# Vector engine's attention-head schedule in the first sequence: placement of the later adaLN modulation units among softmax maxima, mixing, RoPE and head variance

A Trainium2 kernel in raw Bass, reviewed for correctness before it was run.

## The reference

~~~python
import math
import jax, jax.numpy as jnp
from jax import lax
import numpy as np
D_MODEL = 1024
BATCH = 1
SEQ = 256
DEPTH = 1
DEC_BATCH = 1
DEC_SEQ = 512
PAST_LEN = 128
POOL_WINDOWS = (2, 4, 8, 16)
N_POOL_GROUPS = 4
POOL_GROUP_DIM = D_MODEL // 8
POOL_DIM = N_POOL_GROUPS * POOL_GROUP_DIM
N_ATT_HEADS = 8
ATT_HEAD_DIM = D_MODEL // (2 * N_ATT_HEADS)
ATT_V_DIM = 2 * ATT_HEAD_DIM
ATT_DIM = N_ATT_HEADS * ATT_V_DIM
QKV_DIM = 3 * ATT_DIM
IN_DIM = POOL_DIM + QKV_DIM
ROPE_THETA = 10000.0
Q_BLOCK = 128
N_BRANCHES = 2
PEER_HEADS = 8
PEER_KEYS = 128
PEER_EXPERTS = PEER_KEYS * PEER_KEYS
PEER_TOPK = 16
PEER_KEY_DIM = 128
PEER_HALF = PEER_KEY_DIM // 2
TOKEN_CHUNK = 128
NORM_EPS = 1e-6
kernel_name = "hybrid_pool_diffattn_peer_encoder"
def _rmsnorm(x, g):
    xf = x.astype(jnp.float32)
    y = xf * lax.rsqrt(jnp.mean(xf * xf, axis=-1, keepdims=True) + NORM_EPS)
    return (y * g.astype(jnp.float32)).astype(x.dtype)
def _rope_tables(S, dtype):
    inv_freq = 1.0 / (ROPE_THETA ** (jnp.arange(0, ATT_HEAD_DIM, 2, dtype=jnp.float32) / ATT_HEAD_DIM))
    ang = jnp.arange(S, dtype=jnp.float32)[:, None] * inv_freq[None, :]
    ang = jnp.concatenate([ang, ang], axis=-1)[:, None, :]
    return jnp.cos(ang).astype(dtype), jnp.sin(ang).astype(dtype)
def _apply_rope(t, cos, sin):
    t1, t2 = jnp.split(t, 2, axis=-1)
    return t * cos + jnp.concatenate([-t2, t1], axis=-1) * sin
def _multiscale_pool(p, pool_w, pool_scale):
    B, S, _ = p.shape
    pg = p.reshape(B, S, N_POOL_GROUPS, POOL_GROUP_DIM)
    csum = jnp.cumsum(pg.astype(jnp.float32), axis=1)
    csum = jnp.concatenate([jnp.zeros_like(csum[:, :1]), csum], axis=1)
    pos = jnp.arange(S, dtype=jnp.int32)[None, :]
    win = jnp.asarray(POOL_WINDOWS, dtype=jnp.int32)[:, None]
    lo = jnp.clip(pos - win // 2, 0, S)
    hi = jnp.clip(pos + win - win // 2, 0, S)
    gidx = jnp.arange(N_POOL_GROUPS, dtype=jnp.int32)[:, None]
    wsum = csum[:, hi, gidx] - csum[:, lo, gidx]
    cnt = (hi - lo).astype(jnp.float32)[None, :, :, None]
    mean = jnp.transpose(wsum / cnt, (0, 2, 1, 3)).astype(p.dtype)
    mixed = jnp.einsum('bsgc,gce->bsge', mean - pg, pool_w)
    return mixed.reshape(B, S, POOL_DIM) * pool_scale
def _diff_attention(qkv, cos, sin, lam, g_sub, lam_init):
    B, S, _ = qkv.shape
    q, k, v = jnp.split(qkv, 3, axis=-1)
    q = _apply_rope(q.reshape(B, S, 2 * N_ATT_HEADS, ATT_HEAD_DIM), cos, sin)
    k = _apply_rope(k.reshape(B, S, 2 * N_ATT_HEADS, ATT_HEAD_DIM), cos, sin)
    v = v.reshape(B, S, N_ATT_HEADS, ATT_V_DIM)
    nb = S // Q_BLOCK
    qb = jnp.transpose(q.reshape(B, nb, Q_BLOCK, 2 * N_ATT_HEADS, ATT_HEAD_DIM), (1, 0, 2, 3, 4))
    scale = ATT_HEAD_DIM ** -0.5
    def block(q_blk):
        s = jnp.einsum('bqhd,bkhd->bhqk', q_blk, k).astype(jnp.float32) * scale
        pr = jax.nn.softmax(s, axis=-1).reshape(B, N_ATT_HEADS, 2, Q_BLOCK, S)
        a = pr[:, :, 0] - lam * pr[:, :, 1]
        return jnp.einsum('bhqk,bkhe->bqhe', a.astype(v.dtype), v)
    o = lax.map(block, qb)
    o = jnp.transpose(o, (1, 0, 2, 3, 4)).reshape(B, S, N_ATT_HEADS, ATT_V_DIM)
    o = _rmsnorm(o, g_sub) * (1.0 - lam_init)
    return o.reshape(B, S, ATT_DIM)
def _peer(h, w_q, keys, u_tab, v_tab):
    B, S, D = h.shape
    hc = h.reshape(-1, TOKEN_CHUNK, D)
    def chunk(xc):
        q = (xc @ w_q).reshape(TOKEN_CHUNK, PEER_HEADS, 2, PEER_HALF)
        s = jnp.einsum('thpd,hpnd->thpn', q, keys).astype(jnp.float32)
        top_s, top_i = lax.top_k(s, PEER_TOPK)
        cand = top_s[:, :, 0, :, None] + top_s[:, :, 1, None, :]
        best_s, best_j = lax.top_k(cand.reshape(TOKEN_CHUNK, PEER_HEADS, PEER_TOPK * PEER_TOPK), PEER_TOPK)
        i1 = jnp.take_along_axis(top_i[:, :, 0], best_j // PEER_TOPK, axis=-1)
        i2 = jnp.take_along_axis(top_i[:, :, 1], best_j % PEER_TOPK, axis=-1)
        expert = i1 * PEER_KEYS + i2
        g = jax.nn.softmax(best_s, axis=-1)
        u = jnp.take(u_tab, expert, axis=0)
        act = jax.nn.gelu(jnp.einsum('thkd,td->thk', u, xc).astype(jnp.float32), approximate=False) * g
        vv = jnp.take(v_tab, expert, axis=0)
        return jnp.einsum('thk,thkd->td', act.astype(vv.dtype), vv)
    return lax.map(chunk, hc).reshape(B, S, D)
def _trunk(x, c, w_ada, b_ada, g_norm1, w_in, pool_w, pool_scale, w_pool_out,
           lam_q1, lam_k1, lam_q2, lam_k2, g_sub, w_att_out, w_gate, b_gate, w_out,
           g_norm2, w_peer_q, peer_keys, peer_u, peer_v, g_final):
    B, S, D = x.shape
    cos, sin = _rope_tables(S, x.dtype)
    for l in range(DEPTH):
        lam_init = 0.8 - 0.6 * math.exp(-0.3 * l)
        mod = jax.nn.silu(c) @ w_ada[l] + b_ada[l]
        sh1, sc1, gt1, sh2, sc2, gt2 = [m[:, None, :] for m in jnp.split(mod, 6, axis=-1)]
        h = _rmsnorm(x, g_norm1[l]) * (1 + sc1) + sh1
        proj = h @ w_in[l]
        y_pool = _multiscale_pool(proj[..., :POOL_DIM], pool_w[l], pool_scale[l]) @ w_pool_out[l]
        lam = (jnp.exp(jnp.sum(lam_q1[l].astype(jnp.float32) * lam_k1[l].astype(jnp.float32)))
               - jnp.exp(jnp.sum(lam_q2[l].astype(jnp.float32) * lam_k2[l].astype(jnp.float32)))
               + lam_init)
        y_att = _diff_attention(proj[..., POOL_DIM:], cos, sin, lam, g_sub[l], lam_init) @ w_att_out[l]
        gates = jax.nn.sigmoid(h @ w_gate[l] + b_gate[l])
        g_pool, g_att = jnp.split(gates, N_BRANCHES, axis=-1)
        x = x + gt1 * ((g_pool * y_pool + g_att * y_att) @ w_out[l])
        h2 = _rmsnorm(x, g_norm2[l]) * (1 + sc2) + sh2
        x = x + gt2 * _peer(h2, w_peer_q[l], peer_keys[l], peer_u[l], peer_v[l])
    return _rmsnorm(x, g_final)
def setup_inputs(seed: int = 0) -> dict:
    key = jax.random.key(seed)
    ks = jax.random.split(key, 32)
    f32 = jnp.float32
    nrm = lambda k, shape, s: jax.random.normal(k, shape, dtype=f32) * s
    L, D = DEPTH, D_MODEL
    return {
        "x_prompt": nrm(ks[0], (BATCH, SEQ, D), 1.0),
        "x_sample": nrm(ks[1], (DEC_BATCH, DEC_SEQ, D), 1.0),
        "c_prompt": nrm(ks[2], (BATCH, D), 1.0),
        "c_sample": nrm(ks[3], (DEC_BATCH, D), 1.0),
        "w_ada": nrm(ks[4], (L, D, 6 * D), D ** -0.5),
        "b_ada": nrm(ks[5], (L, 6 * D), 0.02),
        "g_norm1": 1.0 + nrm(ks[6], (L, D), 0.02),
        "w_in": nrm(ks[7], (L, D, IN_DIM), D ** -0.5),
        "pool_w": nrm(ks[8], (L, N_POOL_GROUPS, POOL_GROUP_DIM, POOL_GROUP_DIM), POOL_GROUP_DIM ** -0.5),
        "pool_scale": 1.0 + nrm(ks[9], (L, POOL_DIM), 0.1),
        "w_pool_out": nrm(ks[10], (L, POOL_DIM, D), POOL_DIM ** -0.5),
        "lam_q1": nrm(ks[11], (L, ATT_HEAD_DIM), 0.1),
        "lam_k1": nrm(ks[12], (L, ATT_HEAD_DIM), 0.1),
        "lam_q2": nrm(ks[13], (L, ATT_HEAD_DIM), 0.1),
        "lam_k2": nrm(ks[14], (L, ATT_HEAD_DIM), 0.1),
        "g_sub": 1.0 + nrm(ks[15], (L, ATT_V_DIM), 0.02),
        "w_att_out": nrm(ks[16], (L, ATT_DIM, D), ATT_DIM ** -0.5),
        "w_gate": nrm(ks[17], (L, D, N_BRANCHES * D), D ** -0.5),
        "b_gate": nrm(ks[18], (L, N_BRANCHES * D), 0.02),
        "w_out": nrm(ks[19], (L, D, D), D ** -0.5),
        "g_norm2": 1.0 + nrm(ks[20], (L, D), 0.02),
        "w_peer_q": nrm(ks[21], (L, D, PEER_HEADS * PEER_KEY_DIM), D ** -0.5),
        "peer_keys": nrm(ks[22], (L, PEER_HEADS, 2, PEER_KEYS, PEER_HALF), PEER_HALF ** -0.5),
        "peer_u": nrm(ks[23], (L, PEER_EXPERTS, D), D ** -0.5),
        "peer_v": nrm(ks[24], (L, PEER_EXPERTS, D), PEER_HEADS ** -0.5),
        "g_final": 1.0 + nrm(ks[25], (D,), 0.02),
    }
def reference(x_prompt, x_sample, c_prompt, c_sample, w_ada, b_ada, g_norm1, w_in, pool_w,
              pool_scale, w_pool_out, lam_q1, lam_k1, lam_q2, lam_k2, g_sub, w_att_out,
              w_gate, b_gate, w_out, g_norm2, w_peer_q, peer_keys, peer_u, peer_v, g_final):
    y_prompt = _trunk(x_prompt, c_prompt, w_ada, b_ada, g_norm1, w_in, pool_w, pool_scale,
                      w_pool_out, lam_q1, lam_k1, lam_q2, lam_k2, g_sub, w_att_out, w_gate,
                      b_gate, w_out, g_norm2, w_peer_q, peer_keys, peer_u, peer_v, g_final)
    y_sample = _trunk(x_sample, c_sample, w_ada, b_ada, g_norm1, w_in, pool_w, pool_scale,
                      w_pool_out, lam_q1, lam_k1, lam_q2, lam_k2, g_sub, w_att_out, w_gate,
                      b_gate, w_out, g_norm2, w_peer_q, peer_keys, peer_u, peer_v, g_final)
    return (y_prompt, y_sample)
_drawn_inputs = setup_inputs
def setup_inputs(seed=0):
    import zlib
    import numpy as np
    out = dict(_drawn_inputs(seed))
    spreads = {}
    factors = {'g_norm1': 3.728,
     'lam_k1': 3.525,
     'lam_q2': 3.7,
     'lam_k2': 4.762,
     'g_sub': 15.879,
     'b_gate': 7.79,
     'g_norm2': 9.541,
     'g_final': 7.405}
    for name, (base, spread) in spreads.items():
        noise = np.random.default_rng([zlib.crc32(name.encode()), seed]).standard_normal(out[name].shape)
        drawn = base * np.exp(spread * noise) if base else spread * noise
        out[name] = __import__('jax').numpy.asarray(drawn.astype(out[name].dtype))
    for name, factor in factors.items():
        out[name] = (out[name] * factor).astype(out[name].dtype)
    return out
~~~

## The kernel before

This version passed the check below.

Parts that the change does not touch are left out, as marked.

~~~python
from contextlib import ExitStack
import numpy as np
import concourse.bass as bass
from concourse import mybir
F32 = mybir.dt.float32
F32R = mybir.dt.float32r
U32 = mybir.dt.uint32
ALU = mybir.AluOpType
ACT = mybir.ActivationFunctionType
AX = mybir.AxisListType
P = 128
D = 1024
KC = D // P
HEADS = 8
HALF = 64
TOPK = 16
SEQS = (256, 512)
SMAX = max(SEQS)
EPS = 1e-6
LAM_INIT = 0.2
WINDOWS = (2, 4, 8, 16)
PAD = 8
LROW = SMAX + 2 * PAD
STAGE = 64
PHASES = ((0, 1), (2, 3, 4))
GATHERED = 5
WIDTH = tuple(P * len(b) for b in PHASES)
Q_FIRST = (0, 4)
GROUP = (0, 0, 1, 1, 1, 1)
FIRST_STEPS = WIDTH[0] // 4
STEPS = 5 * P // 4
EARLY = 8
LAG = 2
TILE = KC * P
UNIT = 4 * TILE
UNITS_ADA = 12
ADA_FIRST = 4
ADA_RING = 2
UNITS_GROUP = 21
SPLIT_TILES = 4 + 3 * HEADS + 2 * KC
Z_SEARCHES = 3 * (KC // 2 - 1) + 1
ARENA = 26240
NEG = -3.0e38
C_ID, C_ONE, C_ROT, C_IOTA, C_EDGE, C_N = 0, 128, 256, 384, 512, 512 + 4 * 16
# ... lines 45 to 49 left out
def build(nc, consts, params, rope, keys, pool_w, g_final, x_t, weights, c_rows, table, rows_in, outs):
    with ExitStack() as ctx:
        def sb(name, shape, dt=F32):
            return ctx.enter_context(nc.sbuf_tensor(name, shape, dt))
        def sem(name):
            return ctx.enter_context(nc.semaphore(name))
        def scratch(name, *shape):
            return nc.dram_tensor(name, shape, F32, kind="Internal").ap()
# ... lines 58 to 82 left out
        def trunk_sb(name, shape, dt=F32):
            return trunk_memory.enter_context(nc.sbuf_tensor(name, shape, dt))
# ... lines 85 to 144 left out
        h_a, h_b = (h_memory.enter_context(nc.sbuf_tensor(n, [P, 2, KC, w], F32R))
# ... lines 146 to 152 left out
        rows = whole(staged[:])[:, 0:4 * 2 * D].rearrange("p (r n) -> p r n", r=4)
        late = whole(staged[:])[:, 4 * 2 * D:4 * 2 * D + 2 * D].rearrange("p (x n) -> p x n", x=2)
        f_gf, f_gt2 = late[:, 0, :], (whole(hot1[:]), late[:, 1, :])
        x_tok, g_acc = whole(hot2[:]), whole(hot2g[:])
        expert = sel_t[:, 0, P:2 * P].bitcast(U32)
# ... lines 158 to 160 left out
        ps = ctx.enter_context(nc.psum_tensor("ps", [P, 8, 512], F32))
# ... lines 162 to 223 left out
        def unit_landed(eng, u):
            eng.wait_ge(unit_in[u % 2], 16 * (u // 2 + 1))
        def load_scores(eng, early, s):
            u = s if early else s + 16
            after(eng, score_free, u)
            eng.dma_start(score_in[:].rearrange("p a n -> p (a n)"),
                          score_dram[bass.ds(u, 1)].rearrange("a p n -> (a p) n")
                          ).then_inc(score_loaded[0 if early else 1], 16)
        zbanks = ((0, 2, 1, 3), (7, 4, 5, 6))
        ubase = [ADA_RING + g * UNITS_GROUP for g in range(2)]
# ... lines 234 to 403 left out
        def _(pe):
            mm = nc.tensor.matmul
            pe.wait_ge(consts_in, 32)
            for g, S in enumerate(SEQS):
                B = S // P
# ... lines 409 to 452 left out
                def sum_head(m):
                    pe.wait_ge(o_squared, m + 1)
                    after(pe, o_var, m)
                    mm(ps[:, 6, 0:S], ones, sq[:, 0, 0:S], start=True, stop=True).then_inc(o_summed, 1)
                def head(h, par_, do_proj, do_att):
                    hg = 8 * g + h
                    q0 = qbase[g] + (h - 1) * B
# ... lines 460 to 498 left out
                    def rotate(x, i):
# ... lines 500 to 504 left out
                        mm(ps[:, 2, 0:S], rot, qkraw[:, i, 0:S], start=True, stop=True).then_inc(rotated[x], 1)
                    if do_att:
                        scores(0)
                    if do_proj:
                        project("q", 0, 0, copied["v"], hg, part=(0, 0.75))
                    else:
# ... lines 511 to 514 left out
                        gate_part(0, 0, (4, 8))
                    if do_att:
                        if not isinstance(h, int) or h >= 2:
                            sum_head(hg - 2)
# ... lines 519 to 523 left out
                    else:
# ... lines 525 to 528 left out
                        gate_part(0, 1, (4, 8))
                    if do_att:
                        if B > 2:
                            scores(2)
# ... lines 533 to 537 left out
                    else:
                        pe.wait_ge(mix_copied, 4 * g + 4)
                        gate_part(1, 0, (0, 8))
                    if do_att and B > 2:
                        scores(3)
                        turn(2)
                    if do_proj:
                        rotate("k", 1)
                        if B > 2:
                            project("v", 2, 0, part=(1 / B, 3 / B))
                    if do_att and B > 2:
                        turn(3)
                    if do_proj:
                        project("v", 2, 0, part=(1 - 1 / B, 1))
                    if do_att:
                        pe.wait_ge(turned_copied, q0 + B)
                        pe.wait_ge(copied["v"], hg)
# ... lines 555 to 716 left out
        def _(act):
            A = nc.scalar.activation
# ... lines 719 to 723 left out
            for g, S in enumerate(SEQS):
                B = S // P
# ... lines 726 to 760 left out
                def root_variance(x):
                    half = ovar[:, x * HEADS // 2:(x + 1) * HEADS // 2, 0:S]
                    act.wait_ge(o_var, 8 * g + (x + 1) * HEADS // 2)
                    A(half, half, ACT.Sqrt).then_inc(o_rstd, 1)
                def head(h, par_, do_proj, do_att):
                    hg = 8 * g + h
                    q0 = qbase[g] + (h - 1) * B
# ... lines 768 to 802 left out
                    if not do_proj:
                        split_weights(2, b + 10, 0)
                    elif do_att:
                        split_next(h, par_, 2)
                    if do_att:
                        expo(0)
                        if not do_proj:
# ... lines 810 to 816 left out
                    else:
                        mix_out(2)
                        mix_out(3)
                    if do_att:
                        turned_out(1)
                        if B > 2:
# ... lines 823 to 828 left out
                    else:
                        act.wait_ge(gate_done, 2 * KC * g + 2)
                        split_weights(1, b + 10, 1)
                    if do_att:
                        for j in range(2, B):
                            turned_out(j)
# ... lines 835 to 838 left out
                    else:
                        root_variance(0)
                    if do_att:
                        act.wait_ge(pv_done, hg)
                        after(act, o_summed, hg - 1)
# ... lines 844 to 1036 left out
            with act.Fori(1, 7) as i:
                body(0, i)
            body(0, 7, prep=2)
            for stage in range(1, 4):
                c = 8 * stage
                Q = 2 * stage + 2
                body(0, c, stage, Q, opens=True, takes=True)
                with act.Fori(c + 1, c + 4) as i:
                    body(0, i, stage, Q)
                body(0, c + 4, stage, Q + 1, opens=True)
                with act.Fori(c + 5, c + 7) as i:
                    body(0, i, stage, Q + 1)
                body(0, c + 7, stage, Q + 1, prep=stage + 2, last=stage == 3)
            body(1, 0, first=True)
            body(1, 1)
            norm_y(2, small[:, 0:2], small[:, 4:6])
            with act.Fori(2, 31) as i:
                body(1, i)
            body(1, 31, last=True)
            gelu(1, 2 * P - 1, 3)
            split_coef(1, 2 * P - 1, 3)
            split_v(2 * P - 1, 32, 1, -1)
            gathered(P - 1, 3)
            for x, j in enumerate((3, 0, 1, 2)):
                act.wait_ge(y_ready, 2 + x)
                last = A(f_x1b[:, j, :], f_yb[:, j, :] if j < 3 else g_acc, ACT.Square, accum_out=small[:, j:j + 1])
            last.then_inc(y_squared, 1)
            act.wait_ge(y_var, 2)
            A(small[:, 4:8], small[:, 4:8], ACT.Sqrt).then_inc(y_rstd, 1)
        @block.vector
        def _(dve):
            V = nc.vector
            tt, ts, stt = V.tensor_tensor, V.tensor_scalar, V.scalar_tensor_tensor
            iota16 = iota[:, 0:TOPK]
            square = (P, TOPK, TOPK)
            def flat(t):
                return t.rearrange("p a b -> p (a b)")
            def top16(src, spare_, val, idx):
                V.max(val[:, 0:8], src)
                dve.drain()
                V.max_index(idx[:, 0:8], val[:, 0:8], src)
                last = V.match_replace(spare_, val[:, 0:8], src, NEG)
                dve.drain()
                V.max(val[:, 8:16], spare_)
                dve.drain()
                V.max_index(idx[:, 8:16], val[:, 8:16], spare_)
                return last
            def search(early, s, col, part):
                if part == 0:
                    dve.wait_ge(score_loaded[0 if early else 1], 16 * s + 16)
                    V.tensor_copy(jf[:, 0, 0:1], score_in[:, 0, 0:1])
                    dve.drain()
                if part < 2:
                    top16(score_in[:, part, :], cand[:, part].rearrange("p a b -> p (a b)")[:, 0:P], best[:, part, :], besti[:, part, :])
                    if part == 1:
                        dve.drain()
                        V.tensor_copy(bestf[:], besti[:]).then_inc(score_free, 1)
                    dve.drain()
                elif part == 2:
                    tt(cand[:, 0], best[:, 0, :].unsqueeze(2).broadcast_to(square),
                       best[:, 1, :].unsqueeze(1).broadcast_to(square), ALU.add)
                    dve.drain()
                    top16(flat(cand[:, 0]), flat(cand[:, 1]), pair[:], jbest[:])
                    dve.drain()
                    ts(jhalf[:, 0, :], jbest[:], 4, None, ALU.logical_shift_right)
                    ts(jhalf[:, 1, :], jbest[:], TOPK - 1, None, ALU.bitwise_and)
                    dve.drain()
                    V.tensor_copy(jf[:], jhalf[:])
                    dve.drain()
                else:
                    V.tensor_copy(sel[:, 2, bass.ds(col, TOPK)], pair[:])
                    tt(cand[:].rearrange("p x a b -> p (x a) b"),
                       jf[:].rearrange("p x a -> p (x a)").unsqueeze(2).broadcast_to((P, 2 * TOPK, TOPK)),
                       iota16.unsqueeze(1).broadcast_to((P, 2 * TOPK, TOPK)), ALU.is_equal)
                    dve.drain()
                    tt(cand[:], cand[:], bestf[:].unsqueeze(2).broadcast_to((P, 2, TOPK, TOPK)), ALU.mult)
                    dve.drain()
                    V.tensor_reduce(sel[:, 0:2, bass.ds(col, TOPK)], cand[:], AX.X, ALU.add)
                    dve.drain()
            dve.wait_ge(consts_in, 32)
            lamv = par[:, V_LAM:V_LAM + 256].rearrange("p (m k n) -> p m k n", m=2, k=2)
            tt(rtmp[:, 0:128].rearrange("p (m n) -> p m n", m=2), lamv[:, :, 0, :], lamv[:, :, 1, :], ALU.mult)
            dve.drain()
            V.tensor_reduce(small[:, 0:2], rtmp[:, 0:128].rearrange("p (m n) -> p m n", m=2), AX.X,
                            ALU.add).then_inc(lam_dot, 1)
            dve.wait_ge(lam_exp, 1)
            stt(out=nlam[:], in0=small[:, 3:4], scalar=-LAM_INIT, in1=small[:, 2:3], op0=ALU.add, op1=ALU.subtract)
            ts(gsub[:], par[:, V_GSUB:V_GSUB + 1], 1.0 - LAM_INIT, None, ALU.mult)
            four_rows = "p a (b n) -> p (a b) n"
            dumps = [ada_dump] + [y.rearrange(four_rows, n=2 * P) for y in (qkraw, vh, amix)]
            def row_sum(out, tile, g, dump):
                V.tensor_tensor_reduce(out=dump, in0=tile, in1=c_row[:, 4 * g:4 * g + 4, :], scale=1.0, scalar=0.0,
                                       op0=ALU.mult, op1=ALU.add, accum_out=out)
            def first_units(u, home, groups):
                for i in range(4):
                    for g in groups:
                        row_sum(mod[:, 4 * u + i, g:g + 1], home(i), g, home(i) if g else dumps[i])
                dve.drain()
            def add_bias(c0, c1, g):
                tt(mod[:, c0:c1, g], mod[:, c0:c1, g], par[:, V_BADA + c0:V_BADA + c1], ALU.add)
            def one_plus(g, n, v):
                dve.drain()
                stt(out=scl[:, g, n, :], in0=mod[:, 24 * n + 8:24 * n + 16, g], scalar=1.0,
                    in1=par[:, v:v + 8], op0=ALU.add, op1=ALU.mult)
            def later_unit(h, x, i):
                if i == 0:
                    dve.wait_ge(ada_in[x], 16 * h + 32)
                for g in range(2):
                    tile = spare[x][:, 4 * i:4 * i + 4, :]
                    row_sum(modsum[:, i, g:g + 1], tile, g, tile if g else ada_dump)
                if i == 1:
                    c = 4 * h + (4 * ADA_FIRST + 2 * x)
                    dve.drain()
                    tt(mod[:, bass.ds(c, 2), :], modsum[:], par[:, bass.ds(V_BADA + c, 2)].unsqueeze(2).broadcast_to((P, 2, 2)),
                       ALU.add).then_inc(ada_done, 1)
            def ring_tile(u):
                return lambda i: wtile(u, i).rearrange("p (a x) n -> p a (x n)", a=4)
            def home_tile(home):
                return lambda i: home.rearrange("p (i k) (x n) -> p i (k x) n", i=4, x=2)[:, i]
            dve.wait_ge(c_sigmoid, 1)
            tt(c_row, c_row, sigm, ALU.mult)
            dve.drain()
            for u in range(ADA_RING):
                unit_landed(dve, u)
                first_units(u, ring_tile(u), (0, 1))
                dve.sem_inc(ada_done, 1)
            for x, home in enumerate((ovar, obuf)):
                dve.wait_ge(ada_in[x], 16)
                first_units(ADA_RING + x, home_tile(home), (0,))
            add_bias(0, 4 * ADA_FIRST, 0)
            one_plus(0, 0, V_G1)
            dve.drain()
            for g, S in enumerate(SEQS):
                B = S // P
                nsq = 2 * KC * g
                if g:
                    all_done(dve)
                def inverse(dst, src, n):
                    ts(dst, src, 1.0 / n, EPS, ALU.mult, ALU.add)
                    dve.drain()
                    return V.reciprocal(dst, dst)
                def norm(n, dst):
                    dve.wait_ge(sq_summed, nsq + KC * (n + 1))
                    inverse(rstd[:, 0:S], ps[:, 2, 0:S], D).then_inc(var_ready, 1)
                    dve.wait_ge(rstd_ready, 2 * g + n + 1)
                    for c in range(KC):
                        stt(out=dst[:, c, 0:S], in0=hbuf[:, c, 0:S], scalar=scl[:, g, n, c:c + 1],
                            in1=rstd[:, 0:S], op0=ALU.mult, op1=ALU.mult).then_inc(scaled, 1)
                    if n == 0:
                        dve.drain()
                        for c in range(KC):
                            dve.wait_ge(n_rounded, KC * g + c + 1)
                            stt(out=n_lo[:, c, 0:S], in0=hbuf[:, c, 0:S], scalar=mod[:, c, g:g + 1],
                                in1=n_hi[:, c, 0:S].bitcast(F32), op0=ALU.add, op1=ALU.subtract).then_inc(n_split, 1)
                norm(0, hbuf)
                if g == 0:
                    for x, home in enumerate((ovar, obuf)):
                        first_units(ADA_RING + x, home_tile(home), (1,))
                    add_bias(0, 4 * ADA_FIRST, 1)
                    one_plus(1, 0, V_G1)
                    dve.sem_inc(ada_done, 2)
                def head_variance(m):
                    dve.wait_ge(o_summed, m + (8 * g + 1))
                    v = ovar[:, bass.ds(m, 1), 0:S].rearrange("p a s -> p (a s)")
                    inverse(v, ps[:, 6, 0:S], P).then_inc(o_var, 1)
                def head(h, par_, do_proj, do_att):
                    hg = 8 * g + h
                    q0 = qbase[g] + (h - 1) * B
                    def maxima(j):
                        pe_ = j % 2
                        nm = small[:, 4 + 2 * pe_:6 + 2 * pe_]
                        dve.wait_ge(scored, q0 + j + 1)
                        V.tensor_reduce(nm, ps[:, 3:5, 0:S], AX.X, ALU.max)
                        dve.drain()
                        ts(nm, nm, -HALF ** -0.5, None, ALU.mult).then_inc(maxed, 1)
                    def mix(j):
                        pe_ = j % 2
                        zs = small[:, 8 + 2 * pe_:10 + 2 * pe_]
                        dve.wait_ge(expd_ready, q0 + j + 1)
                        after(dve, turned, q0 + j - 1)
                        V.reciprocal(zs, zs)
                        dve.drain()
                        ts(expd[:, pe_, 1, 0:S], expd[:, pe_, 1, 0:S], zs[:, 1:2], nlam[:, 0:1], ALU.mult, ALU.mult)
                        dve.drain()
                        stt(out=amix[:, pe_, 0:S], in0=expd[:, pe_, 0, 0:S], scalar=zs[:, 0:1],
                            in1=expd[:, pe_, 1, 0:S], op0=ALU.mult, op1=ALU.add).then_inc(mixed, 1)
                    def rope_(x, i):
                        dst = qk[:, par_, i, 0:S]
                        dve.wait_ge(copied[x], hg + 1)
                        after(dve, scored, q0)
                        tt(dst, qkraw[:, i, 0:S], cossin[:, 0, 0:S], ALU.mult)
                        dve.wait_ge(rotated[x], hg + 1)
                        tt(rtmp[:, 0:S], ps[:, 2, 0:S], cossin[:, 1, 0:S], ALU.mult)
                        dve.drain()
                        tt(dst, dst, rtmp[:, 0:S], ALU.add).then_inc(roped[x], 1)
                    late = g == 0 and do_proj
                    early = g == 0 and (not isinstance(h, int) or h > 0)
                    if do_att:
                        maxima(0)
                        mix(0)
                    if early:
                        later_unit(h - 1, 1, 0)
                    if do_att:
                        maxima(1)
                        mix(1)
                    if early:
                        later_unit(h - 1, 1, 1)
                    if do_att:
                        if B > 2:
                            maxima(2)
                    if do_proj:
                        rope_("q", 0)
                    if late:
                        later_unit(h, 0, 0)
                    if do_att and B > 2:
                        mix(2)
                        maxima(3)
                    if do_proj:
                        rope_("k", 1)
                    if late:
                        later_unit(h, 0, 1)
                    if do_att:
                        if B > 2:
                            mix(3)
                        if not isinstance(h, int) or h >= 2:
                            head_variance(h - 2)
                head(0, 0, True, False)
                head(1, 1, True, True)
                with dve.Fori(0, HEADS // 2 - 1) as i:
                    head(2 * i + 2, 0, True, True)
                    head(2 * i + 3, 1, True, True)
                head(HEADS, 0, False, True)
                if g == 0:
                    for x in range(2):
                        one_plus(x, 1, V_G2)
                for h in range(HEADS):
                    if h == HEADS // 2:
                        head_variance(HEADS - 1)
                    if h % (HEADS // 2) == 0:
                        dve.wait_ge(o_rstd, 2 * g + h // (HEADS // 2) + 1)
                    stt(out=obuf[:, h, 0:S], in0=obuf[:, h, 0:S], scalar=gsub[:, 0:1], in1=ovar[:, h, 0:S],
                        op0=ALU.mult, op1=ALU.mult).then_inc(o_normed, 1)
                def branches(c, j):
                    z = zbuf[:, bass.ds(c, 1), 0:S].rearrange("p a s -> p (a s)")
                    att = expd[:, j, 1, 0:S]
                    dve.wait_ge(sig_done, c + (8 * g + 1))
                    tt(z, ps[:, zbanks[j][3], 0:S], expd[:, j, 0, 0:S], ALU.mult)
                    tt(att, ps[:, zbanks[j][2], 0:S], att, ALU.mult)
                    dve.drain()
                    tt(z, z, att, ALU.add).then_inc(z_ready, 1)
                with dve.Fori(0, KC // 2 - 1) as i:
                    for j in range(2):
                        branches(2 * i + j, j)
                        if g:
                            for x in range(1 + j):
                                for part in range(4):
                                    search(True, 3 * i + (j + x), 48 * i + 16 * (j + x), part)
                branches(KC - 2, 0)
                if g:
                    for part in range(4):
                        search(True, Z_SEARCHES - 1, 16 * (Z_SEARCHES - 1), part)
                branches(KC - 1, 1)
                dve.wait_ge(x_again, 16 * (g + 1))
                for c in range(KC):
                    dve.wait_ge(out_done, 8 * g + c + 1)
                    stt(out=hbuf[:, c, 0:S], in0=ps[:, c % 2, 0:S], scalar=mod[:, 16 + c, g:g + 1],
                        in1=obuf[:, c, 0:S], op0=ALU.mult, op1=ALU.add).then_inc(x1_ready, 1)
                for k in range(KC):
                    last = ts(diag[:, k, :], ident, mod[:, 40 + k, g:g + 1], None, ALU.mult)
                last.then_inc(diag_ready, 1)
                dve.drain()
                norm(1, obuf)
                if g:
                    with dve.Fori(Z_SEARCHES, 16) as i:
                        for part in range(4):
                            search(True, i, 16 * i, part)
            all_done(dve)
            four = (P, 4, P)
            def each(per_token, tok):
                return per_token[:, bass.ds(tok, 4)].unsqueeze(2).broadcast_to(four)
            def hot_keys(s, col, t, taken):
                j = t % 2
                dve.wait_ge(sel_copied, taken)
                after(dve, hot2g_ready, s - 1)
                tt(hot2[:, j], each(sel_t[:, 1, :], col), iota.unsqueeze(1).broadcast_to(four),
                   ALU.is_equal).then_inc(hot2_ready, 1)
                after(dve, g_done, s - 1)
                tt(hot1[:, j], each(sel_t[:, 0, :], col), iota.unsqueeze(1).broadcast_to(four),
                   ALU.is_equal).then_inc(hot1_ready, 1)
            def split_u(k, t):
                dve.wait_ge(u_hi_ready, k + 1)
                tt(whole(u_lo[:, t % 2]), raw_u[:, t % 4, :], whole(u_hi[:, t % 2]).bitcast(F32),
                   ALU.subtract).then_inc(u_lo_ready, 1)
            def split_v(k, t, takes_over=False):
                if takes_over:
                    dve.wait_ge(v_lo_ready, k)
                dve.wait_ge(v_hi_ready, k + 1)
                tt(v_lo[:, t % 2, :], raw_v[:, t % 4, :], v_hi[:, t % 2, :].bitcast(F32),
                   ALU.subtract).then_inc(v_lo_ready, 1)
            def split_h(n):
                dve.wait_ge(h_hi_ready, n + 1)
                h = (h_a, h_b)[n]
                tt(whole(h[:, 1]), whole(h_raw[n]), whole(h[:, 0]).bitcast(F32),
                   ALU.subtract).then_inc(h_lo_ready, 1)
            def coefficient(n, k, loaded, t):
                dve.wait_ge(gelu_done, k + 1)
                dve.wait_ge(gate_loaded[t % 4 // 2], loaded)
                q = WIDTH[n] // STAGE
                c = coef[:, t % 2, 0:WIDTH[n]].rearrange("p (q s) -> p q s", q=q)
                tt(c, c, gate_in[:, t % 4 // 2, 0:q, t % 2, :], ALU.mult).then_inc(coef_ready, 1)
            def split_coef(n, k, t):
                dve.wait_ge(c_hi_ready, k + 1)
                w = WIDTH[n]
                tt(c_lo[:, t % 2, 0:w], coef[:, t % 2, 0:w], c_hi[:, t % 2, 0:w].bitcast(F32),
                   ALU.subtract).then_inc(c_lo_ready, 1)
            def shift_block(b0, nb):
                h = nb * HEADS
                v = sel[:, 2, b0 * P:(b0 + nb) * P].rearrange("p (h k) -> p h k", k=TOPK)
                V.tensor_copy(gsum[:, 0:h], v[:, :, 0])
                dve.drain()
                tt(v, v, gsum[:, 0:h].unsqueeze(2).broadcast_to((P, h, TOPK)), ALU.subtract).then_inc(shifted, 1)
            def norm_block(b0, nb, n):
                h = nb * HEADS
                v = sel[:, 2, b0 * P:(b0 + nb) * P].rearrange("p (h k) -> p h k", k=TOPK)
                dve.wait_ge(exped, n)
                V.tensor_reduce(gsum[:, 0:h], v, AX.X, ALU.add)
                dve.drain()
                V.reciprocal(gsum[:, 0:h], gsum[:, 0:h])
                dve.drain()
                tt(v, v, gsum[:, 0:h].unsqueeze(2).broadcast_to((P, h, TOPK)), ALU.mult).then_inc(sel_ready, 1)
            def find_experts():
                stt(out=expert, in0=sel[:, 0, P:2 * P], scalar=float(P), in1=sel[:, 1, P:2 * P],
                    op0=ALU.mult, op1=ALU.add).then_inc(expert_ready, 1)
            def row_dot(i, t):
                dve.wait_ge(row_in[t], 16 * i + 16)
                V.tensor_tensor_reduce(out=rows[:, t, 0:D], in0=rows[:, t, 0:D], in1=x_tok, scale=1.0, scalar=0.0,
                                       op0=ALU.mult, op1=ALU.add, accum_out=dot[:, t:t + 1]).then_inc(dotted, 1)
            def row_add(j, t, opens=False):
                if not opens:
                    dve.drain()
                dve.wait_ge(cf_ready, j + 1)
                if opens:
                    ts(g_acc, rows[:, t, D:2 * D], cf[:, t:t + 1], None, ALU.mult).then_inc(row_used, 1)
                else:
                    stt(out=g_acc, in0=rows[:, t, D:2 * D], scalar=cf[:, t:t + 1], in1=g_acc,
                        op0=ALU.mult, op1=ALU.add).then_inc(row_used, 1)
            shift_block(0, 2)
            split_u(0, 0)
            split_h(0)
            norm_block(0, 2, 1)
            for t in range(4):
                hot_keys(t, 4 * t, t, 1)
            with dve.Fori(1, 16) as i:
                for t in range(4):
                    hot_keys(4 * i + t, 16 * i + 4 * t, t, 1)
            def norm_y(part):
                sums, var = small[:, 0:2], small[:, 4:6]
                if part == 0:
                    dve.wait_ge(v_done, P)
                    dve.wait_ge(fin_in, 48)
                    for j in range(2):
                        last = tt(f_ya[:, j, :].rearrange("p (a n) -> p a n", a=2), ps[:, 4 + 2 * j:6 + 2 * j, :],
                                  f_gt2[0].rearrange("p (a n) -> p a n", a=2), ALU.mult)
                    last.then_inc(acc_read, 1)
                elif part == 1:
                    dve.drain()
                    tt(f_ya, f_ya, f_x1a, ALU.add).then_inc(y_ready, 1)
                elif part == 2:
                    dve.wait_ge(y_squared, 1)
                    inverse(var, sums, D).then_inc(y_var, 1)
                else:
                    dve.wait_ge(y_rstd, 1)
                    dve.wait_ge(norm_in, 32)
                    for j in range(2):
                        stt(out=f_ya[:, j, :], in0=f_ya[:, j, :], scalar=var[:, j:j + 1], in1=f_gf,
                            op0=ALU.mult, op1=ALU.mult).then_inc(y_final, 1)
            def body(n, i, stage=0, building=False, search_col=None, first=False, last=False, prep=None):
                for t in range(4):
                    k = 4 * i + (t + P * n)
                    behind = n or not (first and t == 0)
                    m = n - 1 if first and t == 0 else n
                    if first and n and t == LAG:
                        norm_y(0)
                    if behind:
                        coefficient(m, k - 1, 16 * i + (16 * (P // 4) * n + (16 if t else 0)), t + 3)
                    if building:
                        half = (stage + 1) % 2
                        hot_keys(4 * i + (FIRST_STEPS - P // 4 + t), 16 * i + (P * half - P * stage + 4 * t), t, stage + 1)
                    if not (last and n and t == 3):
                        split_u(k + 1, t + 1)
                    if behind:
                        split_coef(m, k - 1, t + 3)
                    if n and not (first and t == 0):
                        split_v(k - 1, t + 3, takes_over=first and t == 1)
                    if n:
                        if first and t == 0:
                            dve.wait_ge(x_in, 16)
                        row_dot(i, t)
                        if not (first and t == 0):
                            row_add(k - (P + 1), (t + 3) % 4, opens=first and t == 1)
                        if first and t == 3:
                            norm_y(1)
                    elif first:
                        for part in (0, 1) if t % 2 == 0 else (2, 3):
                            search(False, t // 2, 16 * (t // 2), part)
                    elif search_col is not None:
                        search(False, i + 1, search_col, t)
                    if prep is not None:
                        if t == 0:
                            shift_block(prep % 2, 1)
                        elif t == 2:
                            norm_block(prep % 2, 1, prep)
                        elif t == 3 and prep == GATHERED:
                            find_experts()
                    if last and n == 0 and t == 1:
                        split_h(1)
            body(0, 0, first=True)
            with dve.Fori(1, 7) as i:
                body(0, i, search_col=16 * i + 16)
            body(0, 7, search_col=P, prep=2)
            for stage in range(1, 4):
                c = 8 * stage
                with dve.Fori(c, c + 7) as i:
                    body(0, i, stage, building=True, search_col=16 * i + (16 + P * (stage % 2) - P * stage))
                body(0, c + 7, stage, building=True, search_col=P * ((stage + 1) % 2) if stage < 3 else None,
                     prep=stage + 2, last=stage == 3)
            body(1, 0, first=True)
# ... lines 1464 to 1493 left out
        def _(pool):
            G = nc.gpsimd
            for g, S in enumerate(SEQS):
                if g:
                    all_done(pool)
                L = S + 2 * PAD
# ... lines 1500 to 1560 left out
def shape_constants():
# ... lines 1562 to 1576 left out
    ang = np.arange(SMAX, dtype=np.float32)[None, :] * np.tile(inv, 4)[:, None]
    rope = np.stack([np.cos(ang), np.sin(ang)], axis=1).astype(np.float32)
    return c, rope
def kernel(**inputs):
# ... lines 1581 to 1629 left out
    ap = {k: nc.dram_tensor(k, v.shape, mybir.dt.from_np(v.dtype), kind="ExternalInput").ap() for k, v in sent.items()}
    outs = [nc.dram_tensor("out_%d" % g, (1, S, D), F32, kind="ExternalOutput").ap() for g, S in enumerate(SEQS)]
# ... lines 1632 to 1636 left out
~~~

## The change

While the heads of the first sequence run, the vector engine also computes the remaining adaLN modulation columns from streamed weight tiles, one unit per `spare` buffer, twice a head. The change stops scattering the halves of each unit between softmax and RoPE steps. Unit 1 of the previous head now runs whole right after the q rotation, and unit 0 of the current head runs whole at the end of the head. The attention steps that the tensor and scalar engines wait for are thus issued earlier, with the modulation work filling the time behind them.

~~~diff
--- before.py
+++ after.py
@@ -1233,34 +1233,31 @@
                     early = g == 0 and (not isinstance(h, int) or h > 0)
                     if do_att:
                         maxima(0)
                         mix(0)
-                    if early:
-                        later_unit(h - 1, 1, 0)
                     if do_att:
                         maxima(1)
                         mix(1)
-                    if early:
-                        later_unit(h - 1, 1, 1)
-                    if do_att:
                         if B > 2:
                             maxima(2)
                     if do_proj:
                         rope_("q", 0)
-                    if late:
-                        later_unit(h, 0, 0)
+                    if early:
+                        for t in range(2):
+                            later_unit(h - 1, 1, t)
                     if do_att and B > 2:
                         mix(2)
                         maxima(3)
                     if do_proj:
                         rope_("k", 1)
-                    if late:
-                        later_unit(h, 0, 1)
                     if do_att:
                         if B > 2:
                             mix(3)
                         if not isinstance(h, int) or h >= 2:
                             head_variance(h - 2)
+                    if late:
+                        for t in range(2):
+                            later_unit(h, 0, t)
                 head(0, 0, True, False)
                 head(1, 1, True, True)
                 with dve.Fori(0, HEADS // 2 - 1) as i:
                     head(2 * i + 2, 0, True, True)
~~~

## The check

The check is the build for the chip, then a run in the instruction-level simulator with its race detector on. The run must end, and the outputs must be finite and agree with the reference within bounds. The ways it can end:

A. it passes
B. a data race: two accesses to the same memory (SBUF, PSUM or DRAM) that nothing orders, a PSUM bank conflict among them
C. a semaphore race: a wait that different increments can meet, or an increment or clear that is not ordered with a wait and can change what the wait sees
D. deadlock or hang: instructions wait on each other for ever, whether the build finds the cycle, the simulator stops, or the run times out
E. NaN or inf turns up in an output or on the way
F. wrong values: finite, but they differ from the reference by more than the check allows
G. a read of memory that was never written or still holds another tile's data, or an access out of bounds
H. the build refuses the kernel: no space, an operand or instruction that the hardware rules do not allow, or a check of the builder such as low-precision accumulation
I. the chip stops the program with an error

## The review, before the run

**Order and counts of the units.** `late` and `early` hold only for g = 0, where B = 2, so the `B > 2` branches drop out. The sequence of units is unchanged: (0,0), (0,1), (1,0) … (7,1). Heads 0 to 7 run `later_unit(h, 0, ·)` and heads 1 to 8 run `later_unit(h - 1, 1, ·)`, 16 units in all. Each raises `ada_done` once, at i == 1. The waits `16 * h + 32` on `ada_in[x]` are unchanged. Safe.

**Deadlock.** Unit 1 now waits behind `rope_("q", 0)`, so behind `copied` and `rotated` of the current head. On PE, three quarters of the q projection already stand directly after `scores(0)`. Unit 0 used to finish after `rope_("k", 1)`. It now also follows `head_variance(h - 2)`, whose `sum_head` PE issues before the k rotation. The DMA program is not shown, so a weight load queued behind `ada_done` cannot be fully ruled out. It looks unlikely.

**`spare[x]`.** The DMA refills it after `ada_done`. That increment rides on the `tt` into `mod`, after a drain that follows all four `row_sum` instructions. The i = 0 and i = 1 tiles are disjoint. In each half, g = 0 reads the tile and g = 1 overwrites it in place. This is a same-engine write after read, which `first_units` already does. Safe.

**`modsum`.** The four accumulator outputs go to four different elements, and the drain at i == 1 precedes their reading. The next unit's writes come after another drain: in `rope_("k", 1)`, or in `maxima(0)` of the next head. Safe.

**`mod`.** Each unit writes its own two columns. `one_plus` drains before it reads them. Safe.

**`rtmp`.** In head 0 the two `rope_` calls now stand back to back. The g = 1 pass already does this, and each call drains after writing `rtmp`. Safe.

**`ada_dump`.** This is the doubtful place. For g = 0 each half writes its full product there: `row_sum(modsum[:, i, g:g+1], tile, g, tile if g else ada_dump)`. The only drain in `later_unit` is under `if i == 1`, after both of that half's row sums. The new loop `for t in range(2): later_unit(h, 0, t)` therefore issues:

1. i = 0, group 0: write `ada_dump`
2. i = 0, group 1: write tile 0
3. i = 1, group 0: write `ada_dump` again
4. i = 1, group 1: write tile 1
5. drain

Instructions 1 and 3 write the same bytes with no drain and no semaphore between them. Before the change a drain always stood there. For unit 1 it was in `maxima(1)` and `mix(1)`; for unit 0 it was in `rope_("k", 1)`.

The passing code treats this as a hazard. `first_units` gives its four group-0 products four homes, `dumps = [ada_dump] + [...]`, borrowing `qkraw`, `vh` and `amix`, and drains before reusing any. Nothing else explains the extra buffers. In the code shown, every other repeated vector write to one region has a drain or a semaphore chain between the two. The Trainium skill's VectorE page likewise says the pipeline flush between vector instructions is not a data-visibility fence.

The discarded product is never read, so the values would be right either way. A race detector that wants same-engine writes ordered would still stop. The first such pair comes in head 0, `later_unit(0, 0, 0)` followed by `later_unit(0, 0, 1)`, and each of the 16 units repeats it. A drain between the halves, or a second dump, would close it.

**Shapes, dtypes, numerics, PSUM.** Operands and arithmetic are untouched, and `later_unit` uses no PSUM. No new uninitialised read.

Least trust: the two undrained writes of `ada_dump`.

A 15, B 77, C 2, D 3, E 0.5, F 1, G 0.5, H 0.5, I 0.5

Forecast: B.

## The result

The version failed with a data race.

~~~text
RaceCondition: Single-core race (core 0)
WRITE(arena) without proper synchronization with prior op WRITE(arena) which is DVE instruction #98, but this WRITE is only synchronized with DVE instructions through #96.
Prior Instruction I-9604 : DVE TENSOR_TENSOR_REDUCE wait:S[ada_in0]>=32 out=[dt.float32@arena_set+15712:[[26240, 128], [512, 4], [1, 256]], dt.float32@modsum_set:[[4, 128], [1, 1]]] in=[dt.float32@arena_set+8448:[[26240, 128], [512, 4], [1, 256]], dt.float32@arena_set+256:[[26240, 128], [512, 4], [1, 256]], 0, 1] isa_opcode=175 verify=True op_name=TENSOR_TENSOR_REDUCE rd1_en=True subdim=0 shape=CustomDveShape.STT imm2=0.0 row=1 perf_max=0 stateful=False 
Current Instruction I-9606 : DVE TENSOR_TENSOR_REDUCE out=[dt.float32@arena_set+15712:[[26240, 128], [512, 4], [1, 256]], dt.float32@modsum_set+2:[[4, 128], [1, 1]]] in=[dt.float32@arena_set+10496:[[26240, 128], [512, 4], [1, 256]], dt.float32@arena_set+256:[[26240, 128], [512, 4], [1, 256]], 0, 1] isa_opcode=175 verify=True op_name=TENSOR_TENSOR_REDUCE rd1_en=True subdim=0 shape=CustomDveShape.STT imm2=0.0 row=1 perf_max=0 stateful=False 
~~~

## The repair

A later version passed the same check. Against the failing version:

~~~diff
--- before.py
+++ after.py
@@ -1135,18 +1135,20 @@
             def add_bias(c0, c1, g):
                 tt(mod[:, c0:c1, g], mod[:, c0:c1, g], par[:, V_BADA + c0:V_BADA + c1], ALU.add)
             def one_plus(g, n, v):
                 dve.drain()
                 stt(out=scl[:, g, n, :], in0=mod[:, 24 * n + 8:24 * n + 16, g], scalar=1.0,
                     in1=par[:, v:v + 8], op0=ALU.add, op1=ALU.mult)
             def later_unit(h, x, i):
                 if i == 0:
                     dve.wait_ge(ada_in[x], 16 * h + 32)
+                else:
+                    dve.drain()
                 for g in range(2):
                     tile = spare[x][:, 4 * i:4 * i + 4, :]
                     row_sum(modsum[:, i, g:g + 1], tile, g, tile if g else ada_dump)
                 if i == 1:
                     c = 4 * h + (4 * ADA_FIRST + 2 * x)
                     dve.drain()
                     tt(mod[:, bass.ds(c, 2), :], modsum[:], par[:, bass.ds(V_BADA + c, 2)].unsqueeze(2).broadcast_to((P, 2, 2)),
                        ALU.add).then_inc(ada_done, 1)
             def ring_tile(u):
~~~

## Why

The fault is in how the two halves of a modulation unit now meet. The new code at the end of a head is `for t in range(2):` with `later_unit(h, 0, t)`. Each half issues two row sums, `row_sum(modsum[:, i, g:g + 1], tile, g, tile if g else ada_dump)`. For g = 0 the full product goes to `ada_dump`, the same bytes for i = 0 and i = 1. In the failing version the only drain in `later_unit` stands under `if i == 1`, after both row sums of that half.

The tool's two instructions can be placed exactly. The prior one waits for `S[ada_in0]>=32`. The code's wait is `16 * h + 32` on `ada_in[x]`, so x = 0 and h = 0, which is the straight-line call `head(0, 0, True, False)`. Its second output is `modsum_set` at offset 0, so i = 0 and g = 0.

The current one writes `modsum_set+2`. `modsum` has two columns per half, so this is i = 1, g = 0. Its tile starts at 10496, which is 8448 + 4 × 512, the second group of four rows of `spare[0]`. Both read `c_row` at 256.

Both write `arena_set+15712` with the same pattern `[512, 4], [1, 256]`, so the overlap is complete. I-9605 falls between them and fits the g = 1 sum of the first half, which writes its own tile and orders nothing.

The prior write is DVE instruction #98, and the current one is ordered with DVE only through #96. The last drain in head 0 before the unit is inside `rope_("k", 1)`, ahead of its final `tt`. That fits a boundary at #96 with the final `tt` as #97, but the log does not print #97.

Before the change, other work always supplied the drain between halves. For unit 0 it was the one in `rope_("k", 1)`. For unit 1 it was those in `maxima(1)` and `mix(1)`. Making the halves adjacent removed an ordering that `later_unit` had relied on without stating it. `first_units` avoids the same clash with four separate `dumps` and a drain per unit.

The repair adds `else:` and `dve.drain()` at the head of `later_unit`, so the half with i = 1 drains before its row sums. The first dump write is then finished before the second is issued. This is real ordering, not a way round the checker. It sits inside the function, so it covers all 16 units, including those of the `early` loop, which has the same shape. The existing drain before the `tt` into `mod` already orders the dump write of i = 1 of one unit with that of i = 0 of the next. The repair has no other line, and the new placement of the units stays.

The log shows only the first pair. That the other units would be reported too follows from the code and was not run. A second dump buffer for i = 1 should also remove the conflict (not run).

## On a chip

Probably only the checker objects: no line shown reads `ada_dump`, so either order of the two writes leaves garbage that nobody uses, while the sums land in separate columns of `modsum`. This rests on the code, some of which is left out. The Trainium skill's VectorE page measures stale data for a same-engine read after a write without a semaphore, but gives no measurement of two writes to one place.

## The review in hindsight

The review named the cause and the first pair correctly. The deciding step was listing the issue order of the merged loop and seeing `ada_dump` written at steps 1 and 3 with the only drain at step 5. It then found where the drain had stood before: in `rope_("k", 1)` for unit 0, and in `maxima(1)` and `mix(1)` for unit 1. The four separate `dumps` in `first_units` gave the supporting evidence that unread output still needs ordering. The forecast location, head 0 with `later_unit(0, 0, 0)` followed by `later_unit(0, 0, 1)`, is what the wait value and the `modsum` offsets in the message confirm. No real flaw stands out.

## What to carry to other kernels

When steps of one engine are moved next to each other, list every drain that stood between them and ask which buffers it was ordering, including drains inside unrelated helpers. A scratch output that nobody reads still counts: two instructions of one engine writing the same bytes with no drain or semaphore between them were reported as a race here. Put the drain inside the function that reuses the buffer, as the repair does, so that this ordering does not depend on the caller's schedule.
